# A change to a kernel

A Trainium2 kernel in raw Bass. Each change is traced through the code before it is run; then its result is given, and at the end why.

## The inputs

From the reference program:

~~~python
D_MODEL = 1024
BATCH = 1
SEQ = 128
DEPTH = 2
DEC_BATCH = 1
DEC_SEQ = 256
PAST_LEN = 128
GRID_W = 64
Q_BLOCK = 128
ROPE_BASE = 10000.0
NORM_EPS = 1e-6
DIFF_HEADS = 4
DIFF_QK_DIM = 32
DIFF_V_DIM = 2 * DIFF_QK_DIM
MLA_HEADS = 4
MLA_Q_RANK = 256
MLA_KV_RANK = 128
MLA_NOPE_DIM = 64
MLA_ROPE_DIM = 32
MLA_V_DIM = 64
GQA_HEADS = 8
GQA_KV_HEADS = 2
GQA_HEAD_DIM = 64
GQA_GROUP = GQA_HEADS // GQA_KV_HEADS
MIX_WIDTH = DIFF_HEADS * DIFF_V_DIM + MLA_HEADS * MLA_V_DIM + GQA_HEADS * GQA_HEAD_DIM
IN_SIZES = (DIFF_HEADS * 2 * DIFF_QK_DIM, DIFF_HEADS * 2 * DIFF_QK_DIM, DIFF_HEADS * DIFF_V_DIM,
            MLA_Q_RANK, MLA_KV_RANK, MLA_ROPE_DIM,
            GQA_HEADS * GQA_HEAD_DIM, GQA_KV_HEADS * GQA_HEAD_DIM, GQA_KV_HEADS * GQA_HEAD_DIM)
PEER_HEADS = 8
PEER_N_KEYS = 128
PEER_N_EXPERTS = PEER_N_KEYS * PEER_N_KEYS
PEER_KEY_DIM = 256
PEER_TOPK = 16
PEER_BLOCK = 128
kernel_name = "hybrid_diffusion_peer_trunk_step"
~~~

The reference program's inputs, by name, type and shape:

~~~text
x_prompt: float32 [1, 128, 1024]
x_sample: float32 [1, 256, 1024]
c: float32 [1, 1024]
cache_diff_k: float32 [1, 2, 128, 4, 2, 32]
cache_diff_v: float32 [1, 2, 128, 4, 64]
cache_mla_ckv: float32 [1, 2, 128, 128]
cache_mla_krope: float32 [1, 2, 128, 32]
cache_gqa_k: float32 [1, 2, 128, 2, 64]
cache_gqa_v: float32 [1, 2, 128, 2, 64]
c_ctx: float32 [1024]
w_mod: float32 [2, 1024, 6144]
b_mod: float32 [2, 6144]
w_in: float32 [2, 1024, 1952]
diff_lambda: float32 [2, 4, 32]
diff_subln_g: float32 [2, 64]
mla_q_norm_g: float32 [2, 256]
mla_kv_norm_g: float32 [2, 128]
mla_w_uq: float32 [2, 256, 384]
mla_w_ukv: float32 [2, 128, 512]
gqa_q_norm_g: float32 [2, 64]
gqa_k_norm_g: float32 [2, 64]
w_out: float32 [2, 1024, 1024]
ln1_g: float32 [2, 1024]
ln1_b: float32 [2, 1024]
ln2_g: float32 [2, 1024]
ln2_b: float32 [2, 1024]
peer_wq: float32 [2, 1024, 2048]
peer_keys: float32 [2, 8, 2, 128, 128]
peer_u: float32 [2, 16384, 1024]
peer_v: float32 [2, 16384, 1024]
~~~

## The kernel

This version passes the check below. Parts that the changes do not touch are left out, as marked.

~~~python
import math
from contextlib import ExitStack
import concourse.bass as bass
from concourse import mybir
F32 = mybir.dt.float32
I32 = mybir.dt.int32
U32 = mybir.dt.uint32
ALU = mybir.AluOpType
ACT = mybir.ActivationFunctionType
X = mybir.AxisListType.X
P = 128
D = 1024
KT = D // P
L = 2
PAST = 128
GRID_W = 64
EPS = 1e-6
ALPHA = (2 * L) ** 0.25
N_EXP = 128 * 128
TOPK = 16
R_HEADS = 8
SLOTS = R_HEADS * TOPK
AQ, AK, AV, CQ, CKV, KR, GQ, GK, GV, WIN = 0, 256, 512, 768, 1024, 1152, 1184, 1696, 1824, 1952
CA_K, CA_V, CA_CKV, CA_KR, CA_GK, CA_GV, CA_N = 0, 256, 512, 640, 672, 800, 928
G_Q, G_K, G_SUB, G_KV, G_CQ, G_N = 0, 64, 128, 192, 320, 576
WT = 2048 + 256
IN_T = 8
IN_C = WIN // IN_T
OUT_T = 4
WQ_T = 8
MOD_T = 4
UQ_N = 384
UKV_N = 512
MATS = 20
SCALE = [32 ** -0.5] * 8 + [96 ** -0.5] * 4 + [64 ** -0.5] * 8
RING = 11
WRING = 3
HALF = SLOTS // 2
GELU_C = (2 / math.pi) ** 0.5
RROWS = 4
BLOCKS = {"P": (0,), "S": (1, 2)}
KEYS = {"P": 1, "S": 3}
def lambda_init(l):
    return 0.8 - 0.6 * math.exp(-0.3 * l)
COST = {"mod": 4, "ln1": 3, "win": 7, "prep": 3, "k_t": 2, "q_t": 4, "q_rope": 1, "qm_t": 1, "cache_t": 2,
        "kv_mla": 5, "heads": 2.5, "mix": 3, "h_t": 2, "wout": 4, "ln_x": 3, "ln_h": 3, "route": 6.5, "topk": 2,
        "pick": 3, "fin": 3, "idx_t": 1}
PREP_PIECES = {"P": 2, "S": 4}
HEAD_TURNS = 3
def common_steps(l, s):
    out = []
    for b in BLOCKS[s]:
        out += [("ln1", l, s, b, 0), ("ln1", l, s, b, 1), ("h_t", l, s, b, 0)]
    out += [("win", l, s, n, 0) for n in range(IN_T)]
    for b in BLOCKS[s]:
        out += [("prep", l, s, b, i) for i in range(PREP_PIECES[s])] + [("k_t", l, s, b, 0)]
    if s == "S":
        out += [("cache_t", l, s, 0, 0)]
    return out + [("kv_mla", l, s, 0, 0)]
def block_steps(l, s, b):
    out = [("q_t", l, s, b, 0), ("q_rope", l, s, b, 0), ("qm_t", l, s, b, 0)]
    out += [("heads", l, s, b, i) for i in range(MATS + HEAD_TURNS)]
    out += [("mix", l, s, b, 0), ("h_t", l, s, b, 1)]
    out += [("wout", l, s, b, n) for n in range(OUT_T)]
    out += [("ln_x", l, s, b, i) for i in range(3)] + [("ln_h", l, s, b, i) for i in range(2)] + [("h_t", l, s, b, 2)]
    for n in range(WQ_T + 1):
        out += [("route", l, s, b, n)]
        if n >= 2:
            out += [("topk", l, s, b, n - 2)]
        if n - 2 == R_HEADS // 2 - 1:
            out += [("pick", l, s, b, i) for i in (0, 1)]
    return out + [("topk", l, s, b, R_HEADS - 1)] + [("pick", l, s, b, i) for i in (2, 3)] + [("idx_t", l, s, b, 0)]
def mod_steps(l, rows_=range(6)):
    return [("mod", l, "", row, c) for row in rows_ for c in range(MOD_T)]
def fill(steps, fillers, after):
    out, todo, due = [], list(fillers), 0
    for x in steps:
        out.append(x)
        due += after.get(x[0], 0)
        out += todo[:int(due)]
        todo, due = todo[int(due):], due % 1
    return out + todo
def weave(l, b, steps, turn=0.5):
    total = sum(COST[x[0]] for x in steps) or 1
    out, cost, u, v = [], 0, 0, 0
    def u_to(n):
        nonlocal u
        while u < n:
            at = min(n, u // HALF * HALF + HALF)
            out.append(("u", l, "", b, (u, at - u)))
            u = at
            if u % HALF == 0:
                out.append(("gelu", l, "", b, u // HALF - 1))
    def v_to(n):
        nonlocal v
        while v < n:
            at = min(n, v // HALF * HALF + HALF)
            if v % HALF == 0:
                out.append(("wdiag", l, "", b, v // HALF))
            out.append(("v", l, "", b, (v, at - v)))
            v = at
    for x in steps:
        out.append(x)
        cost += COST[x[0]]
        u_to(min(SLOTS, int(SLOTS * cost / (turn * total))))
        v_to(max(0, int(HALF * (cost - turn * total) / ((1 - turn) * total)) * 2))
    u_to(SLOTS)
    v_to(SLOTS)
    return out + [("fin", l, "", b, 0)]
def fin_rest(l, b):
    return [("fin", l, "", b, i) for i in (1, 2)]
def plan():
    steps = [("cond", 0, "", 0, 0)] + mod_steps(0, (0, 1))
    prompt = common_steps(0, "P") + block_steps(0, "P", 0)
    cut = prompt.index(("pick", 0, "P", 0, 1)) + 1
    between = {"ln1": 1, "prep": 1, "k_t": 1, "q_t": 1, "mix": 2, "ln_x": 1, "ln_h": 1}
    steps += fill(prompt[:cut], mod_steps(0, (2, 3, 4)), between)
    steps += weave(0, 0, prompt[cut:] + mod_steps(0, (5,)) + common_steps(0, "S") + block_steps(0, "S", 1))
    steps += weave(0, 1, fin_rest(0, 0) + block_steps(0, "S", 2) + mod_steps(1, (0, 1)))
    steps += weave(0, 2, fin_rest(0, 1) + fill(common_steps(1, "P") + block_steps(1, "P", 0), mod_steps(1, (2, 3, 4, 5)),
                                               between))
    steps += weave(1, 0, fin_rest(0, 2) + common_steps(1, "S") + block_steps(1, "S", 1))
    steps += weave(1, 1, fin_rest(1, 0) + block_steps(1, "S", 2))
    steps += weave(1, 2, fin_rest(1, 1)) + fin_rest(1, 2)
    return steps
STEPS = plan()
def banks_used(x):
    kind, l, s, i, e = x
    if kind == "heads":
        return int(e < MATS), int(2 <= e < MATS + 2)
    if kind == "route":
        return (e < WQ_T) + (e > 0), 0
    return {"idx_t": (0, 1), "gelu": (0, e), "cond": (0, 1), "mod": (1, 0), "h_t": (0, 2), "win": (1, 0), "k_t": (0, 2), "q_t": (1, 2), "qm_t": (0, 1),
            "cache_t": (0, 2), "kv_mla": (4 + KEYS.get(s, 0), 0), "wout": (1, 0)}.get(kind, (0, 0))
def walk():
    mm = t = slot = 0
    for x in STEPS:
        yield x, mm, t, slot
        a, b = banks_used(x)
        mm, t = mm + a, t + b
        if x[0] in "uv":
            slot += x[4][1]
GATHERS = [(x[0], (3 * x[1] + x[3]) * SLOTS + x[4][0] + i) for x in STEPS if x[0] in "uv" for i in range(x[4][1])]
def token(i):
    return i // HALF * HALF + i % 2 * 32 + i % HALF // 2
def load_plan():
    at = list(enumerate(STEPS))
    tiles, rows_, biases = [], [], []
    stored = {}
    for i, (kind, l, s, b, e) in at:
        if kind == "mod":
            tiles.append([("mod", l, MOD_T * b + e), i, i])
            if e == 0:
                biases.append([("bias", l, b), i, i])
            if e == MOD_T - 1:
                biases[-1][2] = i
                stored[l, b] = i
        if kind == "win":
            tiles.append([("win", l, b), i, i])
        if kind == "kv_mla":
            tiles.append([("ukv", l, 0), i, i])
        if kind == "q_t":
            tiles.append([("uq", l, 0), i, i])
        if kind == "wout":
            tiles.append([("wout", l, e), i, i])
        if kind == "route" and e < WQ_T:
            tiles.append([("wq", l, e), i, i + 1])
        if kind == "route" and e > 0:
            tiles[-1 - (e < WQ_T)][2] = i
        st = {"P": 0, "S": 1}.get(s, int(b > 0))
        want = {("ln1", 1): (1, 0), ("ln_x", 0): (2,), ("ln_x", 2): ("1g", "1b"), ("ln_h", 1): (4, 3),
                ("fin", 0): (5,), ("fin", 2): ("2g", "2b")}.get((kind, e), ())
        if want and kind == "ln1" and b == 2:
            for r in (-2, -1):
                rows_[r][2] = i
            want = ()
        rows_ += [[("row", l, st, r), i, i] for r in want]
    out = []
    for ring, depth, items in (("tile", WRING, tiles), ("row", RROWS, rows_), ("bias", 1, biases)):
        for n, (what, first, last) in enumerate(items):
            issue = items[n - depth][2] + 1 if n >= depth else 0
            if ring == "row" and not isinstance(what[3], str):
                issue = max(issue, stored[what[1], what[3]] + 1)
            if ring == "bias" and what[1] > 0 and what[2] == 0:
                issue = max(issue, max(i for i, x in at if x[0] == "route" and x[1] == what[1] - 1 and x[3] == 2) + 1)
            assert issue <= first, (what, issue, first)
            out.append((issue, first, ring, n, what))
    for l in range(L):
        ends = [i for i, x in at if x[0] == "heads" and x[1] == l - 1 and x[3] == 2]
        out.append((max(ends) + 2 if ends else 0, max(ends or [0]) + 3, "cache", l, ("cache", l)))
    return sorted(out, key=lambda x: (x[0], x[1])), tiles, rows_
def trunk_program(nc, t_in, t_out):
    with ExitStack() as ctx:
        def sb(name, shape, dt=F32):
            return ctx.enter_context(nc.sbuf_tensor(name, shape, dt))
        def ps(name, shape):
            return ctx.enter_context(nc.psum_tensor(name, shape, F32))
        def sem(name):
            return ctx.enter_context(nc.semaphore(name))
        expert = sb("expert", [P, RING, D])
        wt = sb("wt", [P, WRING, WT])
        rows = sb("rows", [P, RROWS, D])
# ... lines 203 to 205 left out
        wide = sb("wide", [P, 4096])
# ... lines 207 to 211 left out
        ident = sb("ident", [P, P])
        iota = sb("iota", [P, TOPK])
        rope = sb("rope", [P, 2, 192])
        gain = sb("gain", [P, L, G_N])
        neglam = sb("neglam", [P, L])
        small = sb("small", [P, 64])
        newton = sb("newton", [P, 20])
        neg_max = sb("neg_max", [P, MATS])
        row_sum = sb("row_sum", [P, MATS])
        csT = sb("csT", [P, 2, KT])
        i16 = sb("i16", [P, 16, TOPK], U32)
        bi = sb("bi", [P, R_HEADS, TOPK], U32)
        bit = sb("bit", [P, SLOTS], U32)
# ... lines 225 to 229 left out
        acts_t = sb("acts_t", [P, P])
        gelu = sb("gelu", [P, 2, HALF])
        strip = sb("strip", [P, 2, 32 * 32])
        mod_dram = nc.dram_tensor("mod_scratch", (L, 2, 6, D), F32, kind="Internal").ap()
        acc = ps("acc", [P, D])
        mmb = [ps(f"mmb{i}", [P, 512]) for i in range(2)]
        trb = [ps(f"trb{i}", [P, 512]) for i in range(2)]
        ob = [ps(f"ob{i}", [P, 512]) for i in range(2)]
        def cut(t, at, shape):
            n = int(math.prod(shape))
            v = t[:, at:at + n]
            if len(shape) == 2:
                v = v.rearrange("p (a b) -> p a b", b=shape[1])
            if len(shape) == 3:
                v = v.rearrange("p (a b c) -> p a b c", b=shape[1], c=shape[2])
            return v
        def proj(b):
            j = max(b - 1, 0)
            return wide[:, j * WIN:(j + 1) * WIN]
        def part(l, b):
            return (3 * l + b) % 2
        mrow = wide[:, 2 * D:3 * D]
        brow = wide[:, 3 * D:4 * D]
        at = 0
        views = {}
        for name, shape in (("qdT", (2, P)), ("qgT", (4, P)), ("qmT", (4, P)), ("kdT", (2, 384)),
# ... lines 256 to 261 left out
        at = 0
# ... lines 263 to 271 left out
        dlam = cut(area, 0, (L, P))
        cond_rows = area[0:2 * KT, L * P:L * P + P]
        cond_e = area[0:2 * KT, L * P + P:L * P + 2 * P]
        t1, t2 = tmp[:, 0:640], tmp[:, 640:1280]
        const_in = sem("const_in")
        cache_in = sem("cache_in")
        w_in_slot = [sem(f"w_in_slot{i}") for i in range(WRING)]
        rows_in = [sem(f"rows_in{i}") for i in range(RROWS)]
        rows_used = sem("rows_used")
        bias_in = sem("bias_in")
        mod_row = sem("mod_row")
        mod_stored = [sem(f"mod_stored{i}") for i in range(6)]
        mm_full = sem("mm_full")
        mm_free = sem("mm_free")
        t_full = sem("t_full")
        t_free = sem("t_free")
# ... lines 288 to 291 left out
        lam_dots = sem("lam_dots")
        lam_exp = sem("lam_exp")
# ... lines 294 to 318 left out
        def counter():
            seen = {}
            def count(name, n=1):
                seen[name] = seen.get(name, 0) + n
                return seen[name]
            return count
        loads, tile_uses, row_uses = load_plan()
        mm_after = [mm + banks_used(x)[0] for x, mm, _, _ in walk()]
        block = ctx.enter_context(nc.Block())
        @block.sync
        def _(sp):
            for dst, src in ((ident[:], t_in["ident"]), (cond_rows, t_in["cond"]), (iota[:], t_in["iota"]),
                             (rope[:], t_in["rope"]), (gain[:], t_in["gain"].partition_broadcast(P)),
                             (dlam, t_in["dlam"].partition_broadcast(P)),
                             (x[:, 0, :], t_in["x_prompt"]), (x[:, 1, :], t_in["x_sample"][0:P, :]),
                             (x[:, 2, :], t_in["x_sample"][P:2 * P, :])):
                sp.dma_start(dst, src).then_inc(const_in, 16)
            for _, _, ring, n, what in loads:
                if ring == "tile":
                    if n >= WRING:
                        sp.wait_ge(mm_free, mm_after[tile_uses[n - WRING][2]])
                    src = t_in["w_" + what[0]][what[1], what[2]]
                    sp.dma_start(wt[:, n % WRING, 0:src.shape[-1]], src).then_inc(w_in_slot[n % WRING], 16)
                if ring == "row":
                    _, l, st, r = what
                    if n >= RROWS:
                        sp.wait_ge(rows_used, n - RROWS + 1)
                    if isinstance(r, str):
                        src = t_in["ln"][l, int(r[0]) - 1, "gb".index(r[1])]
                    else:
                        sp.wait_ge(mod_stored[r], 16 * (l + 1))
                        src = mod_dram[l, st, r]
                    sp.dma_start(rows[:, n % RROWS, :], src.partition_broadcast(P)).then_inc(rows_in[n % RROWS], 16)
                if ring == "bias":
                    if what[1] > 0 and what[2] == 0:
                        end = max(i for i, y in enumerate(STEPS) if y[0] == "route" and y[1] == what[1] - 1)
                        sp.wait_ge(mm_free, mm_after[end])
                    if n >= 1:
                        sp.wait_ge(mod_row, n)
                    sp.dma_start(brow[0:2, :], t_in["b_mod"][what[1], what[2]].partition_broadcast(2)
                                 ).then_inc(bias_in, 16)
                if ring == "cache":
                    if n > 0:
                        end = max(i for i, y in enumerate(STEPS) if y[0] == "wout" and y[1] == n - 1 and y[3] == 2 and y[4] == 0)
                        sp.wait_ge(mm_free, mm_after[end])
                    sp.dma_start(cache[:], t_in["cache"][n]).then_inc(cache_in, 16)
            ys = 0
            for b, dst in ((0, t_out["y_prompt"]), (1, t_out["y_sample"][0:P, :]), (2, t_out["y_sample"][P:2 * P, :])):
                ys += 1
                sp.wait_ge(y_ready, ys)
                sp.dma_start(dst, x[:, b, :]).then_inc(y_stored, 16)
            sp.wait_ge(y_stored, 16 * ys)
        @block.gpsimd
        def _(pool):
            table = t_in["experts"].rearrange("e (h d) -> (e h) d", h=2)
            pool.memset(strip[:], 0.0).then_inc(strip_zero, 1)
            halves = 0
            at_idx = {}
            for (kind, l, s, b, e), mm, t, slot in walk():
                if kind == "idx_t":
                    at_idx[l, b] = t
                if kind not in "uv":
                    continue
                k0, n = e
                for k in range(k0, k0 + n):
                    g = slot + k - k0
                    if kind == "u" and k % HALF == 0:
                        halves += 1
                        pool.wait_ge(idx_ready, halves)
                    if kind == "v" and k == 0:
                        pool.wait_ge(t_free, at_idx[l, b] + 1)
                    if g >= RING:
                        was, i = GATHERS[g - RING]
                        pool.wait_ge(dot_ready if was == "u" else slot_done, i + 1)
                    if kind == "u":
                        at = eidx[:, part(l, b), k:k + 1]
                    else:
                        at = eidx_t[:, part(l, b), token(k):token(k) + 1]
                    pool.indirect_dma_start(expert[:, g % RING, :], None, table, bass.IndirectOffsetOnAxis(at, 0)
                                            ).then_inc(landed[g % RING], 16)
        @block.tensor
        def _(pe):
            n = counter()
            tile = 0
            def mm_bank(u):
                if u >= 2:
                    pe.wait_ge(mm_free, u - 1)
                return mmb[u % 2]
            def t_bank(u):
                if u >= 2:
                    pe.wait_ge(t_free, u - 1)
                return trb[u % 2]
            def weights():
                nonlocal tile
                pe.wait_ge(w_in_slot[tile % WRING], 16 * (tile // WRING + 1))
                tile += 1
                return wt[:, (tile - 1) % WRING, :]
            for (kind, l, s, b, e), mm, t, slot in walk():
                B = BLOCKS.get(s, ())
                NB, KB = len(B), KEYS.get(s, 0)
                K = KB * P
                j = max(b - 1, 0)
                cols = slice(j * P, (j + 1) * P)
                if kind == "cond":
                    pe.wait_ge(cond_silu, 1)
                    pe.transpose(t_bank(t)[:, 0:16], cond_rows, ident[0:16, 0:16]).then_inc(t_full, 1)
                if kind == "mod":
                    if l == 0 and b == 0 and e == 0:
                        pe.wait_ge(t_free, 1)
                    bank = mm_bank(mm)
                    w = weights()
                    for kt in range(KT):
                        m = pe.matmul(bank[0:2, 0:256], csT[:, :, kt], w[:, kt * 256:(kt + 1) * 256],
                                      start=kt == 0, stop=kt == KT - 1)
                    m.then_inc(mm_full, 1)
                if kind == "h_t":
                    if e == 2:
                        pe.wait_ge(h2_ready, n("h2"))
                        src = h2[:]
# ... lines 438 to 446 left out
                if kind == "win":
                    if b == 0:
                        pe.wait_ge(t_free, t)
                    bank = mm_bank(mm)
                    w = weights()
                    for jj in range(NB):
                        for kt in range(KT):
                            m = pe.matmul(bank[:, jj * 256:jj * 256 + IN_C], hT[:, kt, jj * P:(jj + 1) * P],
                                          w[:, kt * IN_C:(kt + 1) * IN_C], start=kt == 0, stop=kt == KT - 1)
                    m.then_inc(mm_full, 1)
                if kind == "wout":
                    if e == 0:
                        pe.wait_ge(t_free, t)
                    bank = mm_bank(mm)
                    w = weights()
# ... lines 462 to 537 left out
                    def turns(m, u):
                        bank = t_bank(u)
                        pe.wait_ge(mm_free, at_mm[m] + 1)
                        for kb in range(KB):
                            tr = pe.transpose(bank[:, kb * P:(kb + 1) * P], E[:, m % 2, kb * P:(kb + 1) * P], ident[:])
                        tr.then_inc(t_full, 1)
                        at_t[m] = u
# ... lines 545 to 621 left out
        def _(act):
            n = counter()
            def link(ins):
                ins.then_inc(a_seq, 1)
                act.wait_ge(a_seq, n("a_seq"))
            def mm_copy(dst, src_of, u):
                act.wait_ge(mm_full, n("mm_full"))
                act.activation(dst, src_of(mmb[u % 2]), ACT.Copy).then_inc(mm_free, 1)
            def t_wait(u):
                act.wait_ge(t_full, n("t_full"))
                return trb[u % 2]
            act.wait_ge(const_in, 16 * N_CONST)
            act.activation(cond_e, cond_rows, ACT.Exp, scale=-1.0).then_inc(cond_exp, 1)
            act.wait_ge(lam_dots, 2 * L)
            act.activation(small[:, 8:8 + 2 * L], small[:, 0:2 * L], ACT.Exp).then_inc(lam_exp, 1)
            for (kind, l, s, b, e), mm, t, slot in walk():
                B = BLOCKS.get(s, ())
                NB, KB = len(B), KEYS.get(s, 0)
                K = KB * P
                j = max(b - 1, 0)
                cols = slice(j * P, (j + 1) * P)
                if kind == "cond":
                    bank = t_wait(t)
                    act.activation(csT[:], bank[:, 0:16].rearrange("p (s c) -> p s c", s=2), ACT.Copy).then_inc(t_free, 1)
                if kind == "mod":
                    if e == 0:
                        k = n("mod") - 1
                        if k >= 1:
                            act.wait_ge(mod_stored[(k - 1) % 6], 16 * ((k - 1) // 6 + 1))
                    mm_copy(mrow[0:2, e * 256:(e + 1) * 256], lambda bk: bk[0:2, 0:256], mm)
                    if e == MOD_T - 1:
                        act.wait_ge(mod_row, n("mod", 0))
                        act.dma_start(mod_dram[l, :, b, :], mrow[0:2, :]).then_inc(mod_stored[b], 16)
                if kind == "h_t":
                    for half in range(2):
                        bank = t_wait(t + half)
                        act.activation(hT[:, 4 * half:4 * half + 4, cols],
                                       bank[:].rearrange("p (a c) -> p a c", a=4), ACT.Copy).then_inc(t_free, 1)
                if kind == "win":
                    if b == 0 and s == "S":
                        act.wait_ge(kv_stored, n("kv_out", 0))
                        for r in range(6):
                            act.wait_ge(mod_stored[r], 16 * (l + 1))
                    dst = wide[:, 0:NB * WIN].rearrange("p (j c) -> p j c", j=NB)[:, :, b * IN_C:(b + 1) * IN_C]
                    mm_copy(dst, lambda bk: bk[:, 0:NB * 256].rearrange("p (j c) -> p j c", j=NB)[:, :, 0:IN_C], mm)
                if kind == "prep" and e == PREP_PIECES[s] - 1 and s == "P":
# ... lines 668 to 675 left out
                if kind == "k_t":
                    bank = t_wait(t)
                    act.activation(kdT[:, :, cols], bank[:, 0:256].rearrange("p (a c) -> p a c", a=2), ACT.Copy)
                    act.activation(kgT[:, cols], bank[:, 256:384], ACT.Copy)
                    act.activation(ckvT[:, cols], bank[:, 384:512], ACT.Copy).then_inc(t_free, 1)
                    bank = t_wait(t + 1)
                    for h in range(4):
                        m = act.activation(kmT[64:96, h, cols], bank[64:96, 0:P], ACT.Copy)
                    m.then_inc(t_free, 1)
                if kind == "q_t":
                    bank = t_wait(t)
                    act.activation(qdT, bank[:, 0:256].rearrange("p (a c) -> p a c", a=2), ACT.Copy, scale=SCALE[0])
                    act.activation(cqT, bank[:, 256:512].rearrange("p (a c) -> p a c", a=2), ACT.Copy).then_inc(t_free, 1)
                    bank = t_wait(t + 1)
                    act.activation(qgT, bank[:].rearrange("p (a c) -> p a c", a=4), ACT.Copy, scale=SCALE[-1]
                                   ).then_inc(t_free, 1)
                    mm_copy(qm, lambda bk: bk[:, 0:UQ_N], mm)
                if kind == "qm_t":
# ... lines 694 to 712 left out
                    def turned(m, u):
                        bank = t_wait(u)
                        act.activation(ET[:, m % 2, 0:K], bank[:, 0:K], ACT.Copy).then_inc(t_free, 1)
# ... lines 716 to 767 left out
        def _(v):
            n = counter()
            def link(ins):
                ins.then_inc(v_seq, 1)
                v.wait_ge(v_seq, n("v_seq"))
            def inv_sqrt(dst, src, scale):
                w = src.shape[-1]
                val, t = newton[:, 0:w], newton[:, 10:10 + w]
                link(v.tensor_scalar(val, src, scale, EPS, ALU.mult, ALU.add))
                link(v.tensor_scalar(t.bitcast(U32), val.bitcast(U32), 1, None, ALU.logical_shift_right))
                link(v.tensor_scalar(dst.bitcast(U32), t.bitcast(U32), -1.0, float(0x5F3759DF), ALU.mult, ALU.add))
                for _ in range(3):
                    link(v.tensor_tensor(t, dst, dst, ALU.mult))
                    link(v.scalar_tensor_tensor(out=t, in0=t, scalar=-0.5, in1=val, op0=ALU.mult, op1=ALU.mult))
                    link(v.scalar_tensor_tensor(out=dst, in0=t, scalar=1.5, in1=dst, op0=ALU.add, op1=ALU.mult))
            def normed(dst, src):
                for c in range(2):
                    link(v.bn_stats(small[:, 16 + 6 * c:22 + 6 * c], src[:, c * 512:(c + 1) * 512]))
                link(v.bn_aggr(small[:, 28:30], small[:, 16:28]))
                inv_sqrt(small[:, 30:31], small[:, 29:30], 1.0)
                link(v.tensor_scalar(dst, src, small[:, 28:29], small[:, 30:31], ALU.subtract, ALU.mult))
            def rms(p, c0, c1, g0, l):
                link(v.tensor_tensor_reduce(t1[:, 0:c1 - c0], p[:, c0:c1], p[:, c0:c1], 1.0, 0.0,
                                            ALU.mult, ALU.add, small[:, 32:33]))
                inv_sqrt(small[:, 33:34], small[:, 32:33], 1.0 / (c1 - c0))
                link(v.scalar_tensor_tensor(out=p[:, c0:c1], in0=p[:, c0:c1], scalar=small[:, 33:34],
                                            in1=gain[:, l, g0:g0 + c1 - c0], op0=ALU.mult, op1=ALU.mult))
            def head_rms(p, heads, gains):
                w = heads * 64
                a = t1[:, 0:w].rearrange("p (h d) -> p h d", d=64)
# ... lines 798 to 802 left out
                for h0, h1, g in gains:
                    link(v.tensor_tensor(p3[:, h0:h1], p3[:, h0:h1], g.unsqueeze(1).to_broadcast([P, h1 - h0, 64]),
                                         ALU.mult))
            def rotate(p3, groups, half, table):
                w = 2 * half
                cos, sin = table[:, 0:w], table[:, w:2 * w]
# ... lines 809 to 815 left out
                link(v.tensor_tensor(p3, a, c, ALU.add))
            def row():
                k = n("row") - 1
                v.wait_ge(rows_in[k % RROWS], 16 * (k // RROWS + 1))
                return rows[:, k % RROWS, :]
            at_idx_t = at_act_t = None
            v.wait_ge(const_in, 16 * N_CONST)
            for l in range(L):
                for i in range(2):
                    v.tensor_tensor_reduce(t1[:, 64 * l + 32 * i:64 * l + 32 * i + 32], dlam[:, l, 64 * i:64 * i + 32],
                                           dlam[:, l, 64 * i + 32:64 * i + 64], 1.0, 0.0,
                                           ALU.mult, ALU.add, small[:, 2 * l + i:2 * l + i + 1]).then_inc(lam_dots, 1)
                link(v.tensor_scalar(gain[:, l, G_SUB:G_KV], gain[:, l, G_SUB:G_KV], 1.0 - lambda_init(l), None, ALU.mult))
            v.wait_ge(cond_exp, 1)
            link(v.tensor_scalar(cond_e, cond_e, 1.0, None, ALU.add))
            link(v.reciprocal(cond_e, cond_e))
            v.tensor_tensor(cond_rows, cond_rows, cond_e, ALU.mult).then_inc(cond_silu, 1)
            v.wait_ge(lam_exp, 1)
            for l in range(L):
                link(v.tensor_scalar(neglam[:, l:l + 1], small[:, 9 + 2 * l:10 + 2 * l], small[:, 8 + 2 * l:9 + 2 * l],
                                     -lambda_init(l), ALU.subtract, ALU.add))
            for (kind, l, s, b, e), mm, t, slot in walk():
                B = BLOCKS.get(s, ())
                NB, KB = len(B), KEYS.get(s, 0)
                K = KB * P
                p = proj(b) if kind == "prep" else None
                if kind == "mod" and e == MOD_T - 1:
                    v.wait_ge(bias_in, 16 * n("mod"))
                    v.wait_ge(mm_free, mm + 1)
                    v.scalar_tensor_tensor(out=mrow[0:2, :], in0=mrow[0:2, :], scalar=1.0 if b in (1, 4) else 0.0,
                                           in1=brow[0:2, :], op0=ALU.add, op1=ALU.add).then_inc(mod_row, 1)
                if kind == "ln1" and e == 0:
                    v.wait_ge(t_free, t)
                    normed(tok[:], x[:, b, :])
                if kind == "ln1" and e == 1:
                    if b == B[0]:
                        gain_row, shift_row = row(), row()
                    link(v.tensor_tensor(tok[:], tok[:], gain_row, ALU.mult))
                    v.tensor_tensor(tok[:], tok[:], shift_row, ALU.add).then_inc(tok_ready, 1)
                    v.wait_ge(tok_ready, n("tok"))
                    if b == B[-1]:
                        v.sem_inc(rows_used, 2)
                if kind == "prep":
                    if e == 0:
                        v.wait_ge(mm_free, mm)
                        rms(p, CQ, CKV, G_CQ, l)
                        rms(p, CKV, KR, G_KV, l)
# ... lines 863 to 872 left out
                if kind == "q_rope" and s == "S":
                    v.wait_ge(mm_free, mm)
                    rotate(qm.rearrange("p (h d) -> p h d", d=96)[:, :, 64:96], 4, 16, rope[:, b - 1, 0:64])
                    v.sem_inc(roped, 1)
# ... lines 877 to 1005 left out
                if kind == "gelu":
# ... lines 1007 to 1012 left out
                    if e == 0 and at_act_t is not None:
                        v.wait_ge(t_free, at_act_t + 1)
                    if e == 1:
                        at_act_t = t
# ... lines 1017 to 1036 left out
                        v.sem_inc(rows_used, 2)
                        if l == L - 1:
                            v.sem_inc(y_ready, 1)
N_CONST = 9
_OUTS = (("y_prompt", (P, D)), ("y_sample", (2 * P, D)), ("diff_k", (L, P, 256)), ("diff_v", (L, P, 256)),
         ("mla_ckv", (L, P, 128)), ("mla_krope", (L, P, 32)), ("gqa_k", (L, P, 128)), ("gqa_v", (L, P, 128)))
def _tiled(w, width):
    import numpy as np
    layers, rows, cols = w.shape
    v = w.reshape(layers, rows // P, P, cols // width, width)
    return np.ascontiguousarray(v.transpose(0, 3, 2, 1, 4)).reshape(layers, cols // width, P, rows // P * width)
# ... lines 1048 to 1059 left out
def kernel(x_prompt, x_sample, c, cache_diff_k, cache_diff_v, cache_mla_ckv, cache_mla_krope,
# ... lines 1061 to 1066 left out
    A = np.asarray
# ... lines 1068 to 1074 left out
    arrays = {
        "ident": np.eye(P, dtype=np.float32),
        "iota": np.tile(np.arange(TOPK, dtype=np.float32), (P, 1)),
# ... lines 1078 to 1097 left out
    t_in = {k: nc.dram_tensor(f"in_{k}", v.shape, F32, kind="ExternalInput").ap() for k, v in arrays.items()}
    t_out = {k: nc.dram_tensor(f"out_{k}", shape, F32, kind="ExternalOutput").ap() for k, shape in _OUTS}
# ... lines 1100 to 1107 left out
~~~

## The check

Each version is built for the chip and then run in the instruction-level simulator with its race detector on. The run must end, and the outputs must be finite and agree with the reference within bounds. A version can fail by a data race, a semaphore race, a deadlock, NaN or inf, wrong values, a read of memory that it has not written, or a refusal by the build. The simulator fills memory that was never written with NaN and refuses most reads of bytes that still belong to an earlier tile. The race detector takes semaphore waits and drains, with what follows from them, as order. Queue order serves between TensorE's matmuls and transposes, except in the row-tile case below; on another engine it does not order a compute instruction's write after an earlier compute instruction's read, whatever the distance. It also counts as data races, when nothing orders them, two engines on one PSUM bank and 32-partition quadrant, reads included; two matmuls from different row tiles of one tiling mode into one bank and quadrant; and two Pool instructions in which different Q7 cores both read or both write the same 16 partitions, the cores being counted from each operand's start partition. A wait on an engine's compute instruction covers its earlier compute instructions. Most reads of SBUF or PSUM bytes last written under another tensor's name are refused, padding included.

## Change 1, to the kernel above

~~~diff
--- before.py
+++ after.py
@@ -37,14 +37,14 @@
 WRING = 3
 HALF = SLOTS // 2
 GELU_C = (2 / math.pi) ** 0.5
-RROWS = 4
+RROWS = 2
 BLOCKS = {"P": (0,), "S": (1, 2)}
 KEYS = {"P": 1, "S": 3}
 def lambda_init(l):
     return 0.8 - 0.6 * math.exp(-0.3 * l)
 COST = {"mod": 4, "ln1": 3, "win": 7, "prep": 3, "k_t": 2, "q_t": 4, "q_rope": 1, "qm_t": 1, "cache_t": 2,
         "kv_mla": 5, "heads": 2.5, "mix": 3, "h_t": 2, "wout": 4, "ln_x": 3, "ln_h": 3, "route": 6.5, "topk": 2,
-        "pick": 3, "fin": 3, "idx_t": 1}
+        "pick": 3, "fin": 3, "idx_t": 1, "row": 1}
 PREP_PIECES = {"P": 2, "S": 4}
 HEAD_TURNS = 3
 def common_steps(l, s):
@@ -110,8 +110,8 @@
 def fin_rest(l, b):
     return [("fin", l, "", b, i) for i in (1, 2)]
 def plan():
-    steps = [("cond", 0, "", 0, 0)] + mod_steps(0, (0, 1))
     prompt = common_steps(0, "P") + block_steps(0, "P", 0)
+    steps = [("cond", 0, "", 0, 0)] + mod_steps(0, (0,)) + [prompt.pop(0)] + mod_steps(0, (1,))
     cut = prompt.index(("pick", 0, "P", 0, 1)) + 1
     between = {"ln1": 1, "prep": 1, "k_t": 1, "q_t": 1, "mix": 2, "ln_x": 1, "ln_h": 1}
     steps += fill(prompt[:cut], mod_steps(0, (2, 3, 4)), between)
@@ -123,14 +123,29 @@
     steps += weave(1, 1, fin_rest(1, 0) + block_steps(1, "S", 2))
     steps += weave(1, 2, fin_rest(1, 1)) + fin_rest(1, 2)
     return steps
-STEPS = plan()
+def rows_wanted(x):
+    kind, l, s, b, e = x
+    st = {"P": 0, "S": 1}.get(s, int(b > 0))
+    if kind == "ln1" and b == 2:
+        return ()
+    return tuple(16 * l + (2 * r + st if r < 6 else 6 + r) for r in
+                 {("ln1", 1): (1, 0), ("ln_x", 0): (2,), ("ln_x", 2): (6, 7), ("ln_h", 1): (4, 3),
+                  ("fin", 0): (5,), ("fin", 2): (8, 9)}.get((kind, e), ()))
+def with_rows(steps):
+    out = []
+    for x in steps:
+        rows = [("row", x[1], "", 0, j) for j in rows_wanted(x)]
+        out[len(out) - 1:len(out) - 1] = rows
+        out.append(x)
+    return out
+STEPS = with_rows(plan())
 def banks_used(x):
     kind, l, s, i, e = x
     if kind == "heads":
         return int(e < MATS), int(2 <= e < MATS + 2)
     if kind == "route":
         return (e < WQ_T) + (e > 0), 0
-    return {"idx_t": (0, 1), "gelu": (0, e), "cond": (0, 1), "mod": (1, 0), "h_t": (0, 2), "win": (1, 0), "k_t": (0, 2), "q_t": (1, 2), "qm_t": (0, 1),
+    return {"idx_t": (0, 1), "gelu": (0, e), "cond": (0, 1), "mod": (1, 0), "row": (2, 0), "h_t": (0, 2), "win": (1, 0), "k_t": (0, 2), "q_t": (1, 2), "qm_t": (0, 1),
             "cache_t": (0, 2), "kv_mla": (4 + KEYS.get(s, 0), 0), "wout": (1, 0)}.get(kind, (0, 0))
 def walk():
     mm = t = slot = 0
@@ -145,16 +160,10 @@
     return i // HALF * HALF + i % 2 * 32 + i % HALF // 2
 def load_plan():
     at = list(enumerate(STEPS))
-    tiles, rows_, biases = [], [], []
-    stored = {}
+    tiles = []
     for i, (kind, l, s, b, e) in at:
         if kind == "mod":
             tiles.append([("mod", l, MOD_T * b + e), i, i])
-            if e == 0:
-                biases.append([("bias", l, b), i, i])
-            if e == MOD_T - 1:
-                biases[-1][2] = i
-                stored[l, b] = i
         if kind == "win":
             tiles.append([("win", l, b), i, i])
         if kind == "kv_mla":
@@ -167,28 +176,15 @@
             tiles.append([("wq", l, e), i, i + 1])
         if kind == "route" and e > 0:
             tiles[-1 - (e < WQ_T)][2] = i
-        st = {"P": 0, "S": 1}.get(s, int(b > 0))
-        want = {("ln1", 1): (1, 0), ("ln_x", 0): (2,), ("ln_x", 2): ("1g", "1b"), ("ln_h", 1): (4, 3),
-                ("fin", 0): (5,), ("fin", 2): ("2g", "2b")}.get((kind, e), ())
-        if want and kind == "ln1" and b == 2:
-            for r in (-2, -1):
-                rows_[r][2] = i
-            want = ()
-        rows_ += [[("row", l, st, r), i, i] for r in want]
     out = []
-    for ring, depth, items in (("tile", WRING, tiles), ("row", RROWS, rows_), ("bias", 1, biases)):
-        for n, (what, first, last) in enumerate(items):
-            issue = items[n - depth][2] + 1 if n >= depth else 0
-            if ring == "row" and not isinstance(what[3], str):
-                issue = max(issue, stored[what[1], what[3]] + 1)
-            if ring == "bias" and what[1] > 0 and what[2] == 0:
-                issue = max(issue, max(i for i, x in at if x[0] == "route" and x[1] == what[1] - 1 and x[3] == 2) + 1)
-            assert issue <= first, (what, issue, first)
-            out.append((issue, first, ring, n, what))
+    for n, (what, first, last) in enumerate(tiles):
+        issue = tiles[n - WRING][2] + 1 if n >= WRING else 0
+        assert issue <= first, (what, issue, first)
+        out.append((issue, first, "tile", n, what))
     for l in range(L):
         ends = [i for i, x in at if x[0] == "heads" and x[1] == l - 1 and x[3] == 2]
         out.append((max(ends) + 2 if ends else 0, max(ends or [0]) + 3, "cache", l, ("cache", l)))
-    return sorted(out, key=lambda x: (x[0], x[1])), tiles, rows_
+    return sorted(out, key=lambda x: (x[0], x[1])), tiles
 def trunk_program(nc, t_in, t_out):
     with ExitStack() as ctx:
         def sb(name, shape, dt=F32):
@@ -218,7 +214,10 @@
         newton = sb("newton", [P, 20])
         neg_max = sb("neg_max", [P, MATS])
         row_sum = sb("row_sum", [P, MATS])
-        csT = sb("csT", [P, 2, KT])
+        csp = sb("csp", [P, KT, 62])
+        mods = sb("mods", [P, D])
+        sel = sb("sel", [P, 32])
+        plus = sb("plus", [P, 8])
         i16 = sb("i16", [P, 16, TOPK], U32)
         bi = sb("bi", [P, R_HEADS, TOPK], U32)
         bit = sb("bit", [P, SLOTS], U32)
@@ -230,7 +229,6 @@
         acts_t = sb("acts_t", [P, P])
         gelu = sb("gelu", [P, 2, HALF])
         strip = sb("strip", [P, 2, 32 * 32])
-        mod_dram = nc.dram_tensor("mod_scratch", (L, 2, 6, D), F32, kind="Internal").ap()
         acc = ps("acc", [P, D])
         mmb = [ps(f"mmb{i}", [P, 512]) for i in range(2)]
         trb = [ps(f"trb{i}", [P, 512]) for i in range(2)]
@@ -248,8 +246,6 @@
             return wide[:, j * WIN:(j + 1) * WIN]
         def part(l, b):
             return (3 * l + b) % 2
-        mrow = wide[:, 2 * D:3 * D]
-        brow = wide[:, 3 * D:4 * D]
         at = 0
         views = {}
         for name, shape in (("qdT", (2, P)), ("qgT", (4, P)), ("qmT", (4, P)), ("kdT", (2, 384)),
@@ -276,11 +272,11 @@
         const_in = sem("const_in")
         cache_in = sem("cache_in")
         w_in_slot = [sem(f"w_in_slot{i}") for i in range(WRING)]
-        rows_in = [sem(f"rows_in{i}") for i in range(RROWS)]
+        cond_in = sem("cond_in")
         rows_used = sem("rows_used")
-        bias_in = sem("bias_in")
-        mod_row = sem("mod_row")
-        mod_stored = [sem(f"mod_stored{i}") for i in range(6)]
+        mods_zero = sem("mods_zero")
+        mods_in = sem("mods_in")
+        mod_added = sem("mod_added")
         mm_full = sem("mm_full")
         mm_free = sem("mm_free")
         t_full = sem("t_full")
@@ -322,41 +318,31 @@
                 seen[name] = seen.get(name, 0) + n
                 return seen[name]
             return count
-        loads, tile_uses, row_uses = load_plan()
+        loads, tile_uses = load_plan()
         mm_after = [mm + banks_used(x)[0] for x, mm, _, _ in walk()]
         block = ctx.enter_context(nc.Block())
         @block.sync
         def _(sp):
-            for dst, src in ((ident[:], t_in["ident"]), (cond_rows, t_in["cond"]), (iota[:], t_in["iota"]),
-                             (rope[:], t_in["rope"]), (gain[:], t_in["gain"].partition_broadcast(P)),
-                             (dlam, t_in["dlam"].partition_broadcast(P)),
-                             (x[:, 0, :], t_in["x_prompt"]), (x[:, 1, :], t_in["x_sample"][0:P, :]),
-                             (x[:, 2, :], t_in["x_sample"][P:2 * P, :])):
-                sp.dma_start(dst, src).then_inc(const_in, 16)
-            for _, _, ring, n, what in loads:
+            for dst, src in ((ident[:], t_in["ident"]), (cond_rows, t_in["cond"])):
+                sp.dma_start(dst, src).then_inc(cond_in, 16)
+            for i, (_, _, ring, n, what) in enumerate(loads):
                 if ring == "tile":
                     if n >= WRING:
                         sp.wait_ge(mm_free, mm_after[tile_uses[n - WRING][2]])
                     src = t_in["w_" + what[0]][what[1], what[2]]
                     sp.dma_start(wt[:, n % WRING, 0:src.shape[-1]], src).then_inc(w_in_slot[n % WRING], 16)
-                if ring == "row":
-                    _, l, st, r = what
-                    if n >= RROWS:
-                        sp.wait_ge(rows_used, n - RROWS + 1)
-                    if isinstance(r, str):
-                        src = t_in["ln"][l, int(r[0]) - 1, "gb".index(r[1])]
-                    else:
-                        sp.wait_ge(mod_stored[r], 16 * (l + 1))
-                        src = mod_dram[l, st, r]
-                    sp.dma_start(rows[:, n % RROWS, :], src.partition_broadcast(P)).then_inc(rows_in[n % RROWS], 16)
-                if ring == "bias":
-                    if what[1] > 0 and what[2] == 0:
-                        end = max(i for i, y in enumerate(STEPS) if y[0] == "route" and y[1] == what[1] - 1)
-                        sp.wait_ge(mm_free, mm_after[end])
-                    if n >= 1:
-                        sp.wait_ge(mod_row, n)
-                    sp.dma_start(brow[0:2, :], t_in["b_mod"][what[1], what[2]].partition_broadcast(2)
-                                 ).then_inc(bias_in, 16)
+                if i == WRING - 1:
+                    sp.wait_ge(mods_zero, 2)
+                    for ll in range(L):
+                        for st in range(2):
+                            sp.dma_start(mods[16 * ll + st:16 * ll + 12:2, :], t_in["b_mod"][ll]).then_inc(mods_in, 16)
+                        sp.dma_start(mods[16 * ll + 12:16 * ll + 16, :], t_in["ln"][ll].rearrange("n c d -> (n c) d")
+                                     ).then_inc(mods_in, 16)
+                    for dst, src in ((x[:, 0, :], t_in["x_prompt"]), (gain[:], t_in["gain"].partition_broadcast(P)),
+                                     (dlam, t_in["dlam"].partition_broadcast(P)), (rope[:], t_in["rope"]),
+                                     (iota[:], t_in["iota"]), (x[:, 1, :], t_in["x_sample"][0:P, :]),
+                                     (x[:, 2, :], t_in["x_sample"][P:2 * P, :])):
+                        sp.dma_start(dst, src).then_inc(const_in, 16)
                 if ring == "cache":
                     if n > 0:
                         end = max(i for i, y in enumerate(STEPS) if y[0] == "wout" and y[1] == n - 1 and y[3] == 2 and y[4] == 0)
@@ -371,6 +357,8 @@
         @block.gpsimd
         def _(pool):
             table = t_in["experts"].rearrange("e (h d) -> (e h) d", h=2)
+            pool.memset(csp[:], 0.0).then_inc(mods_zero, 1)
+            pool.memset(mods[:], 0.0).then_inc(mods_zero, 1)
             pool.memset(strip[:], 0.0).then_inc(strip_zero, 1)
             halves = 0
             at_idx = {}
@@ -420,6 +408,7 @@
                 j = max(b - 1, 0)
                 cols = slice(j * P, (j + 1) * P)
                 if kind == "cond":
+                    pe.wait_ge(cond_in, 32)
                     pe.wait_ge(cond_silu, 1)
                     pe.transpose(t_bank(t)[:, 0:16], cond_rows, ident[0:16, 0:16]).then_inc(t_full, 1)
                 if kind == "mod":
@@ -427,10 +416,18 @@
                         pe.wait_ge(t_free, 1)
                     bank = mm_bank(mm)
                     w = weights()
+                    at = 30 - 16 * l - 2 * b
+                    n("mods")
                     for kt in range(KT):
-                        m = pe.matmul(bank[0:2, 0:256], csT[:, :, kt], w[:, kt * 256:(kt + 1) * 256],
-                                      start=kt == 0, stop=kt == KT - 1)
+                        q = 32 * (kt % 4)
+                        m = pe.matmul(bank[q:q + 32, 0:256], csp[:, kt, at:at + 32], w[:, kt * 256:(kt + 1) * 256],
+                                      start=kt < 4, stop=kt >= 4, skip_group_check=True)
                     m.then_inc(mm_full, 1)
+                if kind == "row":
+                    pe.wait_ge(mod_added, n("mods", 0))
+                    for half in range(2):
+                        pe.matmul(mm_bank(mm + half)[:], sel[:, e:e + 1].to_broadcast([P, P]),
+                                  mods[:, half * 512:half * 512 + 512], start=True, stop=True).then_inc(mm_full, 1)
                 if kind == "h_t":
                     if e == 2:
                         pe.wait_ge(h2_ready, n("h2"))
@@ -630,10 +627,8 @@
             def t_wait(u):
                 act.wait_ge(t_full, n("t_full"))
                 return trb[u % 2]
-            act.wait_ge(const_in, 16 * N_CONST)
+            act.wait_ge(cond_in, 32)
             act.activation(cond_e, cond_rows, ACT.Exp, scale=-1.0).then_inc(cond_exp, 1)
-            act.wait_ge(lam_dots, 2 * L)
-            act.activation(small[:, 8:8 + 2 * L], small[:, 0:2 * L], ACT.Exp).then_inc(lam_exp, 1)
             for (kind, l, s, b, e), mm, t, slot in walk():
                 B = BLOCKS.get(s, ())
                 NB, KB = len(B), KEYS.get(s, 0)
@@ -642,16 +637,22 @@
                 cols = slice(j * P, (j + 1) * P)
                 if kind == "cond":
                     bank = t_wait(t)
-                    act.activation(csT[:], bank[:, 0:16].rearrange("p (s c) -> p s c", s=2), ACT.Copy).then_inc(t_free, 1)
+                    act.wait_ge(mods_zero, 1)
+                    act.activation(csp[:, :, 30:32], bank[:, 0:16].rearrange("p (s c) -> p c s", s=2), ACT.Copy
+                                   ).then_inc(t_free, 1)
+                if (kind, l, b, e) == ("ln1", 0, 0, 0):
+                    act.wait_ge(lam_dots, 2 * L)
+                    act.activation(small[:, 8:8 + 2 * L], small[:, 0:2 * L], ACT.Exp).then_inc(lam_exp, 1)
                 if kind == "mod":
-                    if e == 0:
-                        k = n("mod") - 1
-                        if k >= 1:
-                            act.wait_ge(mod_stored[(k - 1) % 6], 16 * ((k - 1) // 6 + 1))
-                    mm_copy(mrow[0:2, e * 256:(e + 1) * 256], lambda bk: bk[0:2, 0:256], mm)
-                    if e == MOD_T - 1:
-                        act.wait_ge(mod_row, n("mod", 0))
-                        act.dma_start(mod_dram[l, :, b, :], mrow[0:2, :]).then_inc(mod_stored[b], 16)
+                    n("mm_full")
+                    act.wait_ge(mod_added, n("mods"))
+                    act.sem_inc(mm_free, 1)
+                if kind == "row":
+                    k = n("rows") - 1
+                    if k >= RROWS:
+                        act.wait_ge(rows_used, k - RROWS + 1)
+                    for half in range(2):
+                        mm_copy(rows[:, k % RROWS, half * 512:half * 512 + 512], lambda bk: bk[:], mm + half)
                 if kind == "h_t":
                     for half in range(2):
                         bank = t_wait(t + half)
@@ -660,8 +661,6 @@
                 if kind == "win":
                     if b == 0 and s == "S":
                         act.wait_ge(kv_stored, n("kv_out", 0))
-                        for r in range(6):
-                            act.wait_ge(mod_stored[r], 16 * (l + 1))
                     dst = wide[:, 0:NB * WIN].rearrange("p (j c) -> p j c", j=NB)[:, :, b * IN_C:(b + 1) * IN_C]
                     mm_copy(dst, lambda bk: bk[:, 0:NB * 256].rearrange("p (j c) -> p j c", j=NB)[:, :, 0:IN_C], mm)
                 if kind == "prep" and e == PREP_PIECES[s] - 1 and s == "P":
@@ -816,34 +815,57 @@
                 link(v.tensor_tensor(p3, a, c, ALU.add))
             def row():
                 k = n("row") - 1
-                v.wait_ge(rows_in[k % RROWS], 16 * (k // RROWS + 1))
+                v.wait_ge(mm_free, at_row[k] + 2)
                 return rows[:, k % RROWS, :]
             at_idx_t = at_act_t = None
-            v.wait_ge(const_in, 16 * N_CONST)
-            for l in range(L):
-                for i in range(2):
-                    v.tensor_tensor_reduce(t1[:, 64 * l + 32 * i:64 * l + 32 * i + 32], dlam[:, l, 64 * i:64 * i + 32],
-                                           dlam[:, l, 64 * i + 32:64 * i + 64], 1.0, 0.0,
-                                           ALU.mult, ALU.add, small[:, 2 * l + i:2 * l + i + 1]).then_inc(lam_dots, 1)
-                link(v.tensor_scalar(gain[:, l, G_SUB:G_KV], gain[:, l, G_SUB:G_KV], 1.0 - lambda_init(l), None, ALU.mult))
+            at_row = []
+            v.wait_ge(cond_in, 32)
+            id4 = ident[:].rearrange("p (g c) -> p g c", g=4)
+            link(v.tensor_tensor(sel[:], id4[:, 0], id4[:, 1], ALU.add))
+            link(v.tensor_tensor(sel[:], sel[:], id4[:, 2], ALU.add))
+            link(v.tensor_tensor(sel[:], sel[:], id4[:, 3], ALU.add))
+            scales = ident[:, 0:32].rearrange("p (l c) -> p l c", l=2)
+            link(v.tensor_tensor(plus[:, 0:4].rearrange("p (l c) -> p l c", l=2), scales[:, :, 2:4], scales[:, :, 8:10],
+                                 ALU.add))
+            link(v.tensor_reduce(plus[:, 4:5], plus[:, 0:4], X, ALU.add))
             v.wait_ge(cond_exp, 1)
             link(v.tensor_scalar(cond_e, cond_e, 1.0, None, ALU.add))
             link(v.reciprocal(cond_e, cond_e))
             v.tensor_tensor(cond_rows, cond_rows, cond_e, ALU.mult).then_inc(cond_silu, 1)
-            v.wait_ge(lam_exp, 1)
-            for l in range(L):
-                link(v.tensor_scalar(neglam[:, l:l + 1], small[:, 9 + 2 * l:10 + 2 * l], small[:, 8 + 2 * l:9 + 2 * l],
-                                     -lambda_init(l), ALU.subtract, ALU.add))
+            v.wait_ge(mods_in, 16 * 3 * L)
+            link(v.tensor_scalar(mods[:], mods[:], plus[:, 4:5], None, ALU.add))
+            def lambdas():
+                v.wait_ge(const_in, 16 * N_CONST)
+                for l in range(L):
+                    for i in range(2):
+                        v.tensor_tensor_reduce(t1[:, 64 * l + 32 * i:64 * l + 32 * i + 32],
+                                               dlam[:, l, 64 * i:64 * i + 32], dlam[:, l, 64 * i + 32:64 * i + 64], 1.0,
+                                               0.0, ALU.mult, ALU.add, small[:, 2 * l + i:2 * l + i + 1]
+                                               ).then_inc(lam_dots, 1)
+                    link(v.tensor_scalar(gain[:, l, G_SUB:G_KV], gain[:, l, G_SUB:G_KV], 1.0 - lambda_init(l), None,
+                                         ALU.mult))
+                v.wait_ge(lam_exp, 1)
+                for l in range(L):
+                    link(v.tensor_scalar(neglam[:, l:l + 1], small[:, 9 + 2 * l:10 + 2 * l],
+                                         small[:, 8 + 2 * l:9 + 2 * l], -lambda_init(l), ALU.subtract, ALU.add))
+            full = 0
             for (kind, l, s, b, e), mm, t, slot in walk():
                 B = BLOCKS.get(s, ())
                 NB, KB = len(B), KEYS.get(s, 0)
                 K = KB * P
                 p = proj(b) if kind == "prep" else None
-                if kind == "mod" and e == MOD_T - 1:
-                    v.wait_ge(bias_in, 16 * n("mod"))
-                    v.wait_ge(mm_free, mm + 1)
-                    v.scalar_tensor_tensor(out=mrow[0:2, :], in0=mrow[0:2, :], scalar=1.0 if b in (1, 4) else 0.0,
-                                           in1=brow[0:2, :], op0=ALU.add, op1=ALU.add).then_inc(mod_row, 1)
+                full += banks_used((kind, l, s, b, e))[0] if kind != "heads" else 0
+                if kind == "mod":
+                    k = n("mods") - 1
+                    cs_ = slice(e * 256, e * 256 + 256)
+                    v.wait_ge(mm_full, full)
+                    if k > 0:
+                        v.wait_ge(mod_added, k)
+                    v.tensor_tensor(mods[:, cs_], mods[:, cs_], mmb[mm % 2][:, 0:256], ALU.add).then_inc(mod_added, 1)
+                if kind == "row":
+                    at_row.append(mm)
+                if (kind, l, b, e) == ("ln1", 0, 0, 0):
+                    lambdas()
                 if kind == "ln1" and e == 0:
                     v.wait_ge(t_free, t)
                     normed(tok[:], x[:, b, :])
@@ -1037,7 +1059,7 @@
                         v.sem_inc(rows_used, 2)
                         if l == L - 1:
                             v.sem_inc(y_ready, 1)
-N_CONST = 9
+N_CONST = 7
 _OUTS = (("y_prompt", (P, D)), ("y_sample", (2 * P, D)), ("diff_k", (L, P, 256)), ("diff_v", (L, P, 256)),
          ("mla_ckv", (L, P, 128)), ("mla_krope", (L, P, 32)), ("gqa_k", (L, P, 128)), ("gqa_v", (L, P, 128)))
 def _tiled(w, width):
~~~

### Trace

1. The diff, in order.
- `RROWS` 4 to 2; `COST` gains "row".
- `plan`: the first ln1 step is popped from `prompt` and placed between mod row 0 and mod row 1.
- `rows_wanted` and `with_rows` add "row" steps; `banks_used` gives each two mmb banks.
- `load_plan`: the row and bias rings and their `stored` assert go; tiles stay.
- SBUF: `csT`, `mrow`, `brow` go; `csp`, `mods`, `sel`, `plus` come. The DRAM scratch goes.
- Semaphores: rows_in, bias_in, mod_row and mod_stored go; cond_in, mods_zero, mods_in and mod_added come.
- sync: two early loads, then mods, then seven const loads; row and bias DMAs go.
- gpsimd: memsets of csp and mods.
- PE: mod becomes eight matmuls into four quadrants; row becomes two selecting matmuls.
- ACT: csp copy, lam exp moved, mod frees the bank, row copies; waits on mod_stored go.
- Vector: sel, plus, `lambdas`, mod add, `row()` waits mm_free. `N_CONST` is 7.

2. Mod geometry. `at = 30 - 16*l - 2*b`: l=0,b=0 gives 30, window 30..61 of 62. l=1,b=5 gives 4, window 4..35. The condition pair at columns 30:32 lands at index 16l+2b, so partitions 0,1 for the first row and 26,27 for the last. kt=0..3 start quadrants 0,32,64,96 and kt=4..7 accumulate into the same ones. Each start clears only its own quadrant, as the Trainium skill's PSUM page has the zero region. All use K=128, so only column tiles differ, not row tiles. The geometry fits.

3. Row selection. `sel` sums the four 32-column groups of ident, so column e picks partitions e, e+32, e+64, e+96, which adds the four partial sums. ids: 2r+st for r<6, and 12..15 for the ln rows. The DMA slices 16ll+st : 16ll+12 : 2 fill six rows each, and 12:16 fill the ln rows. `plus` is 1 at partitions 2,3,8,9 and 18,19,24,25, that is rows 1 and 4. The remaining partitions hold zero from the memset. Nothing unwritten enters this matmul.

4. Start-up waits. sync waits `mods_zero` 2 before writing mods. ACT waits `mods_zero` 1 before writing csp, whose memset comes first. Vector waits `mods_in` 96, six DMAs of 16, before `plus` is added, and mod adds come later on the same engine, after `link`. PE's mod reads csp after `t_free` 1, on the ACT copy. x, gain and rope are read only from ln1 on, after `lambdas()` waits 7*16. ACT's lam exp sits at the same ln1 step, with lam_dots raised there by Vector. No cycle appears.

5. Does ACT's `act.sem_inc(mm_free, 1)` in mod overtake an earlier `mm_copy`? It waits only for `mod_added`. Take rows u, u+1 followed by mod u+2: PE starts u+2 at mm_free u+1, so copy u+1 may be unfinished when ACT reaches the increment. The PSUM page says a sequencer-only increment may run before earlier engine work is complete. The check, however, takes a wait on an engine's instruction as covering its earlier ones, and both increments come from ACT. A hazard on paper, uncertain in the check.

6. Does Vector's `full` agree with mm_full? First mod: 1. At mod (0,1,3) it includes seven mods and two row banks, 10 in all, which matches PE's then_incs. Later routes lie in lines left out, so layer 1 is not decided here.

7. Row ring depth 2. Row k≥2 waits rows_used k-1. For k=2, that is 1, raised by ln1's `sem_inc(rows_used, 2)`. The later row pairs stand after the preceding consumer: the pair for ln_x 2 sits behind ln_x 0. Some consuming lines are left out; no wait on a later step shows.

8. Where do row steps land relative to mod steps? `out[len(out) - 1:len(out) - 1] = rows` inserts before the previous step, one step early. The list before ln1 e=1 is: index 0 cond, 1-4 mod row 0, 5 ln1 e=0, 6-9 mod row 1. Its length is 10, so rows go in at 9, before ("mod",0,"",1,3). The order becomes mod(1,2), row 2, row 0, mod(1,3), ln1 e=1.

9. Does PE's wait save it? At row, `pe.wait_ge(mod_added, n("mods", 0))` counts only the mods PE has passed: 4+3 = 7. The eighth add, which writes mods[:,768:1024] with scale row 1's product, is not covered. PE cannot reach mod(1,3) before these row matmuls. So `mods[:, 512:1024]` is read with columns 768..1023 of partition 2 holding only bias plus 1, and the other quadrants holding zero for that row. Vector's later add waits mm_full 10, behind the row matmuls, so the accesses are ordered. It is a stale value by construction, finite and without a race.

10. Is the row fetched again? `row()` in ln1 e=1 waits `at_row[k] + 2` and uses that copy directly as `gain_row`. The condition's contribution to a quarter of the prompt's layer-0 scale is lost, on every schedule.

11. The other fill. After the pop, fillers before ln_h e=1 are: ln1 1, prep 2, k_t 1, q_t 1, mix 2, ln_x 3, ln_h e=0 1, making 11. Before the change two ln1 steps gave 12, exactly rows 2,3,4. Now mod(4,3) comes after ln_h e=1, and the rows are inserted before the eleventh filler, mod(4,2). Row 8 (r=4) therefore lacks its tiles 2 and 3, columns 512..1023. The removed assert on `stored` tested this kind of order. In layer 1 both ln1 steps remain, giving 12, yet the insertion before the twelfth again drops row 4's last tile.

12. Remaining operands. mmb is the only PSUM input of the mod add; mods and the output are fp32 in SBUF. The row matmul writes 512 fp32, one bank. Pool touches no PSUM. The strided partition DMA steps through dim 0. None of these lines shows a refusal.

13. Weighing. Steps 8 to 11 are certain on every schedule: row matmuls read modulation rows before their last tiles are added, with initialised memory and ordered accesses. The ordering worry of step 5 and the hidden mm_full counts are only possible. The forecast is a run that ends with finite but wrong outputs, beginning with the prompt's layer-0 scale.

Verdict before the run: it gives wrong values (chance of passing: 4 in 100).

### Result

The version failed with a semaphore race.

~~~text
SemaphoreRace: Activation (I-13099) increments semaphore 111:mm_free from 11 to 12 and is not ordered after PE (I-6650)'s wait for it >= 11, which can be met by Activation (I-13097) (incremented it to 11) and also by this update: on hardware the wait may pass after either.
~~~

## Trying a fix

Step 5: I-13099 is the `sem_inc` of mod (0,1,3), 11 to 12; I-13097 is the preceding row copy, to 11; PE's wait is for bank 12. The increment must follow earlier copies, so ACT waits for `mm` first. Steps 8 to 11 need mending too: row placement and `between`.

~~~diff
--- before.py
+++ after.py
@@ -114,5 +114,5 @@
     steps = [("cond", 0, "", 0, 0)] + mod_steps(0, (0,)) + [prompt.pop(0)] + mod_steps(0, (1,))
     cut = prompt.index(("pick", 0, "P", 0, 1)) + 1
-    between = {"ln1": 1, "prep": 1, "k_t": 1, "q_t": 1, "mix": 2, "ln_x": 1, "ln_h": 1}
+    between = {"ln1": 1, "prep": 1, "k_t": 1, "q_t": 1, "mix": 2, "ln_x": 1, "ln_h": 2}
     steps += fill(prompt[:cut], mod_steps(0, (2, 3, 4)), between)
     steps += weave(0, 0, prompt[cut:] + mod_steps(0, (5,)) + common_steps(0, "S") + block_steps(0, "S", 1))
@@ -136,5 +136,5 @@
     for x in steps:
         rows = [("row", x[1], "", 0, j) for j in rows_wanted(x)]
-        out[len(out) - 1:len(out) - 1] = rows
+        out += rows
         out.append(x)
     return out
@@ -647,4 +647,6 @@
                     n("mm_full")
                     act.wait_ge(mod_added, n("mods"))
+                    if mm > 0:
+                        act.wait_ge(mm_free, mm)
                     act.sem_inc(mm_free, 1)
                 if kind == "row":
~~~

Waiting for `mm`, the count of all earlier banks, orders each mod increment after the copies that PE's wait counts. Rows now stand directly before their consumers, and twelve fillers precede `ln_h` 1 in layer 0, thirteen in layer 1, so rows 3 and 4 are complete. The risk lies in left-out lines: `mm_full` in heads or route may disagree with `full`, or another `mm_free` user may race. A pass is likelier than not. Chance of passing: 77 in 100.

The patched version passed the check.

The run confirms that the race on mm_free is gone and the outputs agree; the patched version was not run on a chip. The added wait cures the race. Moving the rows and raising `"ln_h"` to 2 mend the stale rows, though no run tested those hunks alone. The one-step-early rows are given up everywhere; holding them back only behind a mod would keep the rest. The forecast's worry over `mm_full` and left-out `mm_free` users was a guess.

## Why change 1 failed

The deciding rule comes from the message and the Trainium skill's PSUM page: a bare increment on the sequencer, with no wait or drain before it that covers the earlier engine work, does not mark the completion of that work; one attached to the engine instruction does. Before the change each mod's `mm_copy` carried its own. On a chip nothing guarantees the order, so a copied row could be corrupted or the bank collide. The eight matmuls and the add stand in between, but they do not order the increment after the copy. This was not run on a chip.

The second rule is that a `row` step must follow the last tile of its modulation row, since PE's wait on `mod_added` covers only the mods that PE has already issued. The removed `stored` assert had guarded this.

The trace in hindsight. Step 5 reached the cause and let it go. It assumed that "a wait on an engine's instruction as covering its earlier ones" and "both increments come from ACT" might order them. Neither helps: the increment is no engine instruction, and either update could meet PE's wait. Following `pe.wait_ge(mm_free, u - 1)` to u=12 would have shown it. Step 13 then ranked it as only possible, though the check flags missing order whatever the timing.

Step 6 miscounted. Two row steps use four banks, so at mod(1,3) `full` is 7 + 4 + 1 = 12, not 10, and the "mm_full 10" of step 9 is likewise 12.

Steps 8 and 10 hold in the printed code as a second fault, stale modulation rows, and so do step 9 apart from that count and step 11 for layer 0; no run shows the fault alone.

The last sentence of step 11 is false. It leaves out `weave`, which runs over the layer-1 steps before `with_rows` does. After mod(4,3) of layer 1 the printed costs come to 227.5 of 336, so `v_to` goes from 42 to 44 and puts a "v" step behind that mod. The rows of `ln_h` 1 are inserted before this "v" step and so after mod(4,3), and row 4 is complete there. Step 13, which calls steps 8 to 11 certain, is too wide by the same case. The patched version lacks it: `out += rows` puts the rows behind the last tile, and `"ln_h": 2` restores twelve fillers before ln_h 1 in layer 0.

To carry over. When a copy that signalled on completion is replaced by a bare `sem_inc` on a counting semaphore shared with engine-attached increments, take each waited value and ask whether the bare increment can supply it before the preceding copy completes. It is safe when it is ordered after that wait, or after the increments that the wait counts.
